# A change to a kernel

A Trainium2 kernel in Tile. Each change is traced through the code before it is run; then its result is given, and at the end why.

## The inputs

From the reference program:

~~~python
D_MODEL = 1024
BATCH = 1
SEQ = 1024
DEPTH = 1
CHUNK = 64
SGU_BLOCK = 128
SGU_WIDTH = D_MODEL
SGU_GROUPS = 8
SGU_GROUP_DIM = SGU_WIDTH // SGU_GROUPS
RWKV_HEAD = 64
RWKV_WIDTH = D_MODEL
RWKV_HEADS = RWKV_WIDTH // RWKV_HEAD
DECAY_LORA = max(32, int(round(1.8 * D_MODEL ** 0.5 / 32)) * 32)
ICLR_LORA = max(32, int(round(1.8 * D_MODEL ** 0.5 / 32)) * 32)
GATE_LORA = max(32, int(round(0.6 * D_MODEL ** 0.8 / 32)) * 32)
D_FF = int(round(8 * D_MODEL / 3 / 128)) * 128
CONV_WIDTH = 3
LN_EPS = 1e-5
GN_EPS = 64e-5
ALPHA = (2.0 * DEPTH) ** 0.25
BETA = (8.0 * DEPTH) ** -0.25
SHIFT_W = 3 * RWKV_WIDTH + DECAY_LORA + ICLR_LORA + GATE_LORA
IN_COLS = 2 * SGU_WIDTH + SHIFT_W + 2 * D_MODEL
IN_SPLITS = [SGU_WIDTH, 2 * SGU_WIDTH, 2 * SGU_WIDTH + SHIFT_W]
RWKV_SPLITS = [RWKV_WIDTH, 2 * RWKV_WIDTH, 3 * RWKV_WIDTH, 3 * RWKV_WIDTH + DECAY_LORA,
               3 * RWKV_WIDTH + DECAY_LORA + ICLR_LORA]
_first_inputs = setup_inputs
~~~

The reference program's inputs, by name, type and shape:

~~~text
x: float32 [1, 1024, 1024]
ln_in_g: float32 [1024]
ln_in_b: float32 [1024]
w_in: float32 [1, 1024, 7456]
b_gate: float32 [1, 2048]
mu_shift: float32 [1, 3360]
sgu_ln_g: float32 [1, 1024]
sgu_ln_b: float32 [1, 1024]
w_s: float32 [1, 8, 128, 128]
b_s: float32 [1, 8, 128]
w0: float32 [1, 1024]
w2: float32 [1, 64, 1024]
a0: float32 [1, 1024]
a2: float32 [1, 64, 1024]
g2: float32 [1, 160, 1024]
k_k: float32 [1, 1024]
k_a: float32 [1, 1024]
r_k: float32 [1, 16, 64]
lnx_g: float32 [1, 1024]
lnx_b: float32 [1, 1024]
w_o: float32 [1, 1024, 1024]
ln1_g: float32 [1, 1024]
ln1_b: float32 [1, 1024]
w_up: float32 [1, 1024, 5376]
conv_w: float32 [1, 3, 2688]
conv_b: float32 [1, 2688]
w_down: float32 [1, 2688, 1024]
ln2_g: float32 [1, 1024]
ln2_b: float32 [1, 1024]
~~~

## The kernel

This version passes the check below. Parts that the changes do not touch are left out, as marked.

~~~python
from contextlib import ExitStack
import numpy as np
import concourse.bass as bass
from concourse import mybir
from concourse._compat import with_exitstack
from concourse.masks import make_identity
F32 = mybir.dt.float32
F32R = mybir.dt.float32r
AF = mybir.ActivationFunctionType
ALU = mybir.AluOpType
AX = mybir.AxisListType
P = 128
D = 1024
S = 1024
HT = 512
KT = 8
NCH = 8
NPAIR = 8
FF = 2688
NF = FF // P
GRP = 3
ALPHA = 2.0 ** 0.25
LN_EPS = 1e-5
GN_EPS = 64e-5
DECAY_C = float(np.exp(-0.5))
C_W0, C_A0, C_KK, C_KA, C_RK, C_LG, C_LB = (8 * i for i in range(7))
C_BGA, C_BGB, C_MUR, C_MUK, C_MUV = (56 + 8 * i for i in range(5))
C_MUL = 96
C_CW = 99
C_CB = C_CW + 3 * NF
NPAR = C_CB + NF
T_U, T_V, T_R, T_K, T_VAL, T_L, T_GA, T_GB = 0, 8, 16, 24, 32, 40, 43, 51
@with_exitstack
def hybrid_block(ctx: ExitStack, tc, x, w_in, w_loc, pars, rows, bs, ws, w2a2, g2, w_o, w_up, w_dn, out):
    nc = tc.nc
    V, A, G, T = nc.vector, nc.scalar, nc.gpsimd, nc.tensor
    const = ctx.enter_context(tc.tile_pool(name="const", bufs=1))
    dram = ctx.enter_context(tc.tile_pool(name="dram", bufs=1, space=bass.MemoryType.DRAM))
    tiny = ctx.enter_context(tc.tile_pool(name="tiny", bufs=4))
    xl_d = dram.tile([KT, P, D], F32, name="xl_d")
    v_d = dram.tile([KT, P, KT, P], F32, name="v_d")
    m_d = dram.tile([KT, P, S], F32, name="m_d")
    a_d = [dram.tile([64, 1040], F32, name=f"a_d{i}") for i in range(2)]
    y_d = [dram.tile([64, 1040], F32, name=f"y_d{i}") for i in range(2)]
    x_d = [dram.tile([64, 1040], F32, name=f"x_d{i}") for i in range(2)]
    ident = const.tile([P, P], F32, name="ident")
    make_identity(nc, ident)
    par = const.tile([P, NPAR], F32, name="par")
    nc.sync.dma_start(par, pars)
    omu = const.tile([P, 27], F32, name="omu")
    V.tensor_scalar(omu, par[:, C_MUR:C_MUR + 27], -1.0, 1.0, ALU.mult, ALU.add)
    oka = const.tile([P, 8], F32, name="oka")
    V.tensor_scalar(oka, par[:, C_KA:C_KA + 8], -1.0, 1.0, ALU.mult, ALU.add)
    eps_ln = const.tile([P, 1], F32, name="eps_ln")
    G.memset(eps_ln, LN_EPS)
    eps_gn = const.tile([P, 1], F32, name="eps_gn")
    G.memset(eps_gn, GN_EPS)
    bones = const.tile([P, P], F32, name="bones")
# ... lines 59 to 61 left out
    cm = const.tile([P, P], F32, name="cm")
    V.scalar_tensor_tensor(cm, bones, -1.0 / 64.0, ident, ALU.mult, ALU.add)
    b2 = bones.rearrange("p (h c) -> p h c", h=2)[:, :, 0]
    tri = const.tile([P, P], F32, name="tri")
    G.memset(tri, 1.0)
    for q in range(2):
        rs = slice(64 * q, 64 * q + 64)
        G.affine_select(out=tri[rs, 0:64], in_=tri[rs, 0:64], pattern=[[1, 64]], compare_op=ALU.is_gt,
                        fill=0.0, base=0, channel_multiplier=-1)
        G.affine_select(out=tri[rs, 64:128], in_=tri[rs, 64:128], pattern=[[1, 64]], compare_op=ALU.is_ge,
                        fill=0.0, base=0, channel_multiplier=-1)
    msk1 = const.tile([P, 64], F32, name="msk1")
    msk2 = const.tile([P, 64], F32, name="msk2")
# ... lines 75 to 84 left out
        G.affine_select(out=msk1[o:o + 32, c:c + 16], in_=msk1[o:o + 32, c:c + 16], pattern=[[0, 16]],
                        compare_op=ALU.is_ge, fill=0.0, base=-16, channel_multiplier=1)
    smask = const.tile([P, HT], F32, name="smask")
    G.memset(smask, 1.0)
    G.memset(smask.rearrange("p (c t) -> p c t", t=64)[:, :, 0:1], 0.0)
    def rstd_of(var, eps, scale=1.0, n=1, tag="rs"):
        s = tiny.tile([P, n], F32, name="rs_s", tag=tag + "s")
        A.activation(s, var, AF.Sqrt, bias=eps, scale=scale)
        r = tiny.tile([P, n], F32, name="rs_r", tag=tag + "r")
        V.reciprocal(r, s)
        return r
    def layer_norm(dst, src, g_bc, b_bc):
        st = tiny.tile([P, 2, 6], F32, name="ln_st")
        for q in range(2):
            V.bn_stats(st[:, q, :], src[:, q * HT:(q + 1) * HT])
        mv = tiny.tile([P, 2], F32, name="ln_mv")
        V.bn_aggr(mv, st)
        r = rstd_of(mv[:, 1:2], eps_ln)
        V.tensor_scalar(dst, src, mv[:, 0:1], r, ALU.subtract, ALU.mult)
        V.tensor_tensor(dst, dst, g_bc, ALU.mult)
        G.tensor_tensor(dst, dst, b_bc, ALU.add)
    def split(hi, lo, raw, hi_eng="a", lo_eng="g"):
        if hi_eng == "a":
            A.copy(hi, raw)
        else:
            V.tensor_copy(hi, raw)
        (G if lo_eng == "g" else V).tensor_tensor(lo, raw, hi.bitcast(F32), ALU.subtract)
    def mm3(ps, lh, ll, rh, rl, first, last):
        T.matmul(ps, lh, rh, start=first, stop=False)
        T.matmul(ps, lh, rl, start=False, stop=False)
        T.matmul(ps, ll, rh, start=False, stop=last)
    st_t = ExitStack()
    tpool = st_t.enter_context(tc.tile_pool(name="tpool", bufs=1))
    xh = [tpool.tile([P, KT, HT], F32R, name=f"xh{h}") for h in range(2)]
    xlo = [tpool.tile([P, KT, HT], F32R, name=f"xlo{h}") for h in range(2)]
    with ExitStack() as st:
        ap = st.enter_context(tc.tile_pool(name="ap", bufs=1))
        aw = st.enter_context(tc.tile_pool(name="aw", bufs=3))
        ps_t = st.enter_context(tc.tile_pool(name="ps_ta", bufs=3, space=bass.MemoryType.PSUM))
        ps_v = st.enter_context(tc.tile_pool(name="ps_va", bufs=4, space=bass.MemoryType.PSUM))
        zrow = ap.tile([64, 1040], F32, name="zrow")
# ... lines 126 to 129 left out
        bc = [ap.tile([P, D], F32, name=f"bc{i}") for i in range(4)]
        for i in range(4):
            nc.scalar.dma_start(bc[i], rows[i:i + 1, :].partition_broadcast(P))
        wvh = [ap.tile([P, D], F32R, name=f"wvh{k}") for k in range(KT)]
        wvl = [ap.tile([P, D], F32R, name=f"wvl{k}") for k in range(KT)]
        for n in range(KT):
            h, off = n // 4, (n % 4) * P
            xt = aw.tile([P, D], F32, name="xt")
# ... lines 138 to 140 left out
            for q in range(2):
                pt = ps_t.tile([P, 4, P], F32, name="pt")
# ... lines 143 to 147 left out
        for k in range(KT):
            wr = aw.tile([P, D], F32, name="wvr")
            nc.sync.dma_start(wr, w_loc[k])
            split(wvh[k], wvl[k], wr, lo_eng="v" if k % 2 else "g")
        for n in range(KT):
            h, off = n // 4, (n % 4) * P
            vt = aw.tile([P, D], F32, name="vt")
            for j in range(2):
                pv = ps_v.tile([P, HT], F32, name="pv")
# ... lines 157 to 163 left out
    with ExitStack() as st:
        ep = st.enter_context
        lo_p = ep(tc.tile_pool(name="lora", bufs=1))
        wp = ep(tc.tile_pool(name="wp", bufs=2))
        fp = ep(tc.tile_pool(name="fp", bufs=6))
        b1 = ep(tc.tile_pool(name="b1", bufs=1))
        b2p = ep(tc.tile_pool(name="b2p", bufs=2))
        ivp = ep(tc.tile_pool(name="ivp", bufs=3))
        sm = ep(tc.tile_pool(name="sm", bufs=2))
        ps_m = ep(tc.tile_pool(name="ps_m", bufs=2, space=bass.MemoryType.PSUM))
        ps_p = ep(tc.tile_pool(name="ps_p", bufs=3, space=bass.MemoryType.PSUM))
        ps_c = ep(tc.tile_pool(name="ps_c", bufs=2, space=bass.MemoryType.PSUM))
        ps_y = ep(tc.tile_pool(name="ps_y", bufs=1, space=bass.MemoryType.PSUM))
        def load_w(t):
            wr = wp.tile([P, D], F32, name="wr", bufs=1)
            nc.sync.dma_start(wr, w_in[t])
            wh = wp.tile([P, D], F32R, name="wh")
            wl = wp.tile([P, D], F32R, name="wl")
            split(wh, wl, wr)
            return wh, wl
        def gemm(w, h, m=P):
            ps = ps_m.tile([P, HT], F32, name="ps")
            for k in range(KT):
                mm3(ps[0:m, :], w[0][:, k * P:k * P + m], w[1][:, k * P:k * P + m],
                    xh[h][:, k, :], xlo[h][:, k, :], k == 0, k == KT - 1)
            return ps
        def shifted(dst, ps, prev, mu, om, m=P):
            sh = b2p.tile([P, HT + 1], F32, name="sh")
            if prev is None:
                G.memset(sh[0:m, 0:1], 0.0)
            else:
                G.tensor_copy(sh[0:m, 0:1], prev[0:m, HT:HT + 1])
            A.mul(sh[0:m, 1:HT + 1], ps[0:m, :], mu[0:m])
            V.scalar_tensor_tensor(dst, ps[0:m, :], om[0:m], sh[0:m, 0:HT], ALU.mult, ALU.add)
            return sh
        wa = lo_p.tile([P, S], F32, name="wa")
        gd0 = lo_p.tile([P, S], F32, name="gd0")
        gd1 = lo_p.tile([32, S], F32, name="gd1")
        for i, (dst, m) in enumerate(((wa, P), (gd0, P), (gd1, 32))):
            w = load_w(T_L + i)
            prev = None
            for h in range(2):
                ps = gemm(w, h, m)
                sl = dst[:, h * HT:(h + 1) * HT]
                prev = shifted(sl, ps, prev, par[:, C_MUL + i:C_MUL + i + 1], omu[:, 24 + i:25 + i], m)
                if i == 0:
                    A.activation(sl[0:64], sl[0:64], AF.Tanh)
                else:
                    A.activation(sl, sl, AF.Sigmoid)
        gen = {}
        def stage_g(p):
            for nm, base, mc in (("k", T_K, 1), ("r", T_R, 0), ("v", T_VAL, 2)):
                w = load_w(base + p)
                prev = None
                for h in range(2):
                    ps = gemm(w, h)
                    dst = b2p.tile([P, HT], F32, name="t_" + nm)
                    prev = shifted(dst, ps, prev, par[:, C_MUR + 8 * mc + p:C_MUR + 8 * mc + p + 1],
                                   omu[:, 8 * mc + p:8 * mc + p + 1])
                    gen[nm, p, h] = dst
            l2 = b2p.tile([P, P], F32, name="l2")
            nc.sync.dma_start(l2, w2a2[:, p * P:(p + 1) * P])
            lg = b2p.tile([P, P], F32, name="lg")
            nc.sync.dma_start(lg, g2[0:P, p * P:(p + 1) * P])
            lg1 = b2p.tile([32, P], F32, name="lg1")
            nc.sync.dma_start(lg1, g2[P:160, p * P:(p + 1) * P])
            gen["lw", p] = (l2, lg, lg1)
        def c8(t):
            return t.rearrange("p (c t) -> p c t", t=64)
        HD = (slice(0, 64), slice(64, 128))
        def stage_prep(p, h):
            pc = lambda base: par[:, base + p:base + p + 1]
            l2, lg, lg1 = gen["lw", p]
            hs = slice(h * HT, (h + 1) * HT)
            r, k, v = gen["r", p, h], gen["k", p, h], gen["v", p, h]
            psw = ps_p.tile([P, HT], F32, name="pp")
            T.matmul(psw, l2[0:64, :], wa[0:64, hs], start=True, stop=True)
            sg = fp.tile([P, HT], F32, name="f")
            A.activation(sg, psw, AF.Sigmoid, bias=pc(C_W0))
            psa = ps_p.tile([P, HT], F32, name="pp")
            T.matmul(psa, l2[64:128, :], wa[64:128, hs], start=True, stop=True)
            a = fp.tile([P, HT], F32, name="f")
            A.activation(a, psa, AF.Sigmoid, bias=pc(C_A0))
            cs = fp.tile([P, HT], F32, name="f")
            V.tensor_tensor_scan(cs, smask, sg, 0.0, ALU.mult, ALU.add)
            gam = b2p.tile([P, NCH, 65], F32, name="gam")
            G.memset(gam[:, :, 0:1], 1.0)
            A.activation(gam[:, :, 1:65], c8(cs), AF.Exp, scale=-DECAY_C)
            gin = fp.tile([P, HT], F32, name="f")
            A.activation(gin, cs, AF.Exp, scale=DECAY_C)
            sq = fp.tile([P, HT], F32, name="f")
            A.activation(sq, k, AF.Square, scale=pc(C_KK))
            pk = ps_p.tile([P, HT], F32, name="pp")
            for i in range(4):
                T.matmul(pk[:, 2 * i:2 * i + 2], sq[:, i * P:(i + 1) * P], b2, start=True, stop=True)
            mx = tiny.tile([P, 8], F32, name="mx")
            V.tensor_scalar_max(mx, pk[:, 0:8], 1e-24)
            sr = tiny.tile([P, 8], F32, name="sr")
            A.activation(sr, mx, AF.Sqrt)
            rn = tiny.tile([P, 8], F32, name="rn")
            V.reciprocal(rn, sr)
            prn = ps_p.tile([P, HT], F32, name="pp")
            for i in range(4):
                for hd in range(2):
                    T.matmul(prn[HD[hd], i * P:(i + 1) * P], rn[:, 2 * i + hd:2 * i + hd + 1].to_broadcast([P, 64]),
                             ident, start=True, stop=True)
            kkn = fp.tile([P, HT], F32, name="f")
            V.scalar_tensor_tensor(kkn, k, pc(C_KK), prn, ALU.mult, ALU.mult)
            ar = [b2p.tile([P, NCH, 2, 64], F32, name=f"ar{hd}") for hd in range(2)]
            bk = b1.tile([P, NCH, 2, 64], F32, name="bk")
            t1 = fp.tile([P, HT], F32, name="f")
            V.tensor_tensor(t1, kkn, a, ALU.mult)
            t2 = fp.tile([P, HT], F32, name="f")
            V.tensor_scalar(t2, a, pc(C_KA), oka[:, p:p + 1], ALU.mult, ALU.add)
            kh = fp.tile([P, HT], F32, name="f")
            V.tensor_tensor(kh, t2, k, ALU.mult)
            for hd in range(2):
                rs = HD[hd]
                V.scalar_tensor_tensor(ar[hd][rs, :, 0, :], c8(kkn)[rs], -1.0, gam[rs, :, 0:64], ALU.mult, ALU.mult)
                V.tensor_tensor(ar[hd][rs, :, 1, :], c8(r)[rs], gam[rs, :, 1:65], ALU.mult)
                V.tensor_tensor(bk[rs, :, hd, :], c8(t1)[rs], c8(gin)[rs], ALU.mult)
                V.tensor_tensor(bk[rs, :, 1 - hd, :], c8(kh)[rs], c8(gin)[rs], ALU.mult)
            bo = fp.tile([P, HT], F32, name="f")
            V.scalar_tensor_tensor(bo, r, pc(C_RK), kh, ALU.mult, ALU.mult)
            psb = ps_p.tile([P, HT], F32, name="pp")
            T.matmul(psb, bones, bo, start=True, stop=True)
            bv = b2p.tile([P, HT], F32, name="bv")
            V.tensor_tensor(bv, psb, v, ALU.mult)
            nb = b2p.tile([P, NCH, 2, 64], F32, name="nb")
            for hd in range(2):
                rs = HD[hd]
                ot = HD[1 - hd]
                for q in range(2):
                    pg = ps_p.tile([P, 4, 2, 64], F32, name="pp")
# ... lines 298 to 302 left out
                    V.tensor_tensor(nb[rs, cc, :, :], pg[rs], tb[rs], ALU.mult)
                    V.tensor_tensor(ar[hd][ot, cc, :, :], pg[ot], tb[ot], ALU.mult)
            bkt = b1.tile([P, NCH, P], F32, name="bkt")
            for q in range(2):
                pb = ps_p.tile([P, 4, P], F32, name="pp")
                for c in range(4):
                    T.transpose(pb[:, c, :], bk[:, 4 * q + c, :, :], ident)
                A.copy(bkt[:, 4 * q:4 * q + 4, :], pb)
            sv = [b1.tile([P, NCH, 64], F32, name=f"sv{hd}") for hd in range(2)]
            uv = [b1.tile([P, NCH, 64], F32, name=f"uv{hd}") for hd in range(2)]
            pv = ps_p.tile([P, NCH, 64], F32, name="pp")
# ... lines 314 to 317 left out
            for hd in range(2):
                ot = HD[1 - hd]
                A.copy(sv[hd][ot], pv[ot])
                V.tensor_copy(uv[hd][ot], pv[ot])
            i = h
            av = a_d[i].rearrange("(h c b) e -> h c (b e)", h=2, c=NCH)[:, :, 0:4096]
            for hd in range(2):
                nc.sync.dma_start(av[hd].rearrange("c (s t) -> s c t", t=64), nb[HD[hd], :, 0, :])
            da = b1.tile([64, 16, 16], F32, name="da")
            nc.sync.dma_start(da, a_d[i][:, 0:1024].rearrange("u (s t) -> u s t", t=64)[:, :, 0:16])
            yd = b1.tile([64, 16, 16], F32, name="yd")
            E = V
            E.tensor_copy(yd, da)
            E.memset(yd.rearrange("u s t -> u (s t)")[:, 0:256:17], 1.0)
            for s in range(1, 15):
                n = 15 - s
                tm = b1.tile([64, 64], F32, name="tm", bufs=2)
# ... lines 335 to 338 left out
            xd = b1.tile([64, 16, 16], F32, name="xd")
            E.tensor_copy(xd, yd.rearrange("u s t -> u t s"))
            y1 = ivp.tile([P, NCH, 64], F32, name="iv")
            x1 = ivp.tile([P, NCH, 64], F32, name="iv")
            for src, dd, dst in ((yd, y_d[i], y1), (xd, x_d[i], x1)):
                nc.sync.dma_start(dd[:, 0:1024].rearrange("u (s t) -> u s t", t=64)[:, :, 0:16], src)
                dv = dd.rearrange("(h c b) e -> h c (b e)", h=2, c=NCH)[:, :, 0:4096]
                for hd in range(2):
                    nc.sync.dma_start(dst[HD[hd]], dv[hd].rearrange("c (s t) -> s c t", t=64))
            def prod(lhs, rhs):
                pr = ps_p.tile([P, NCH, 64], F32, name="pp")
                for c in range(NCH):
                    for rs in HD:
                        T.matmul(pr[rs, c, :], lhs[rs, c], rhs[rs, c], start=True, stop=True)
                return pr
            def mb(m):
                return m.unsqueeze(1).to_broadcast([P, NCH, 64])
            a0 = nb[:, :, 0, :]
            r1 = ivp.tile([P, NCH, 64], F32, name="iv")
            V.tensor_tensor(r1, prod(a0, x1), mb(msk1), ALU.mult)
            x2, y2 = x1, y1
            px2 = prod(y1, r1)
            py2 = prod(r1, y1)
            V.tensor_tensor(x2, px2, x1, ALU.add)
            V.tensor_tensor(y2, py2, y1, ALU.add)
            r2 = ivp.tile([P, NCH, 64], F32, name="iv")
            V.tensor_tensor(r2, prod(a0, x2), mb(msk2), ALU.mult)
            y3 = b2p.tile([P, NCH, 64], F32, name="y3")
            V.tensor_tensor(y3, prod(r2, y2), y2, ALU.add)
            gen["u", p, h] = (ar, bkt, sv, uv, nb, y3, gam, bv)
        carry = {}
        def stage_chain(p, h):
            ar, bkt, sv, uv, nb, y3, gam, bv = gen["u", p, h]
# ... lines 372 to 377 left out
            py = ps_y.tile([P, NCH, 64], F32, name="py")
            for c in range(NCH):
                lastc = h == 1 and c == NCH - 1
                px = ps_c.tile([P, 64], F32, name="pc")
                for hd in range(2):
                    T.matmul(px[HD[hd], :], ar[hd][:, c, 0, :], sv[hd][:, c, :], start=True, stop=True)
                xs = sm.tile([P, 64], F32, name="xs")
# ... lines 385 to 387 left out
                if not lastc:
                    sgm = sm.tile([P, 64], F32, name="sgm")
# ... lines 390 to 392 left out
                pu = ps_c.tile([P, 64], F32, name="pc")
                for rs in HD:
                    T.matmul(pu[rs, :], y3[rs, c, :], xs[rs, :], start=True, stop=True)
                V.tensor_copy(uv[0][HD[0], c, :], pu[HD[0], :])
                A.copy(uv[1][HD[1], c, :], pu[HD[1], :])
                if not lastc:
                    pst = ps_c.tile([P, 64], F32, name="pc")
                    for hd in range(2):
                        T.matmul(pst[HD[hd], :], bkt[:, c, HD[hd]], uv[hd][:, c, :], start=True, stop=True)
                    if c == NCH - 1:
                        cr = sm.tile([P, 64], F32, name="cr", bufs=1)
# ... lines 404 to 410 left out
                for hd in range(2):
                    rs = HD[hd]
                    T.matmul(py[rs, c, :], nb[rs, c, 1, :], uv[hd][rs, c, :], start=False, stop=True)
            l2, lg, lg1 = gen["lw", p]
            pc = lambda base: par[:, base + p:base + p + 1]
            hs = slice(h * HT, (h + 1) * HT)
            yq = fp.tile([P, NCH, 64], F32, name="f")
            A.activation(yq, py, AF.Square)
            ssq = tiny.tile([P, NCH], F32, name="ssq")
            V.tensor_reduce(ssq, yq, AX.X, ALU.add)
            rg = rstd_of(ssq, eps_gn, scale=1.0 / 64.0, n=NCH, tag="gn")
            yn = fp.tile([P, NCH, 64], F32, name="f")
            V.tensor_tensor(yn, py, rg.unsqueeze(2).to_broadcast([P, NCH, 64]), ALU.mult)
            pt = ps_p.tile([P, HT], F32, name="pp")
            for c in range(NCH):
                for rs in HD:
                    T.matmul(pt[rs, c * 64:c * 64 + 64], yn[rs, c, :], ident[rs, rs], start=True, stop=True)
            yf = fp.tile([P, HT], F32, name="f")
            A.activation(yf, pt, AF.Identity, bias=pc(C_LB), scale=pc(C_LG))
            G.tensor_tensor(yf, yf, bv, ALU.add)
            psg = ps_p.tile([P, HT], F32, name="pp")
            T.matmul(psg, lg, gd0[:, hs], start=True, stop=False)
            T.matmul(psg, lg1, gd1[:, hs], start=False, stop=True)
            yb = b2p.tile([P, HT], F32, name="yb", bufs=3)
            V.tensor_tensor(yb, yf, psg, ALU.mult)
            gen["yb", p, h] = yb
        def stage_sgu(p):
            wst = b1.tile([P, P], F32, name="wst")
            nc.scalar.dma_start(wst, ws[p])
            bsb = b1.tile([P, P], F32, name="bsb")
            nc.scalar.dma_start(bsb, bs[p:p + 1, :].partition_broadcast(P))
            pw = ps_p.tile([P, P], F32, name="pp")
            T.transpose(pw, wst, ident)
            wsT = b1.tile([P, P], F32, name="wst")
            A.copy(wsT[0:64, :], pw[0:64, :])
            A.copy(wsT[64:128, 64:128], pw[64:128, 64:128])
            G.memset(wsT[64:128, 0:64], 0.0)
            wu = load_w(T_U + p)
            gus = []
            for h in range(2):
                vt = fp.tile([P, 4, P], F32, name="f")
                nc.scalar.dma_start(vt, v_d[p][:, 4 * h:4 * h + 4, :])
                pz = ps_p.tile([P, 4, P], F32, name="pp")
                for n in range(4):
                    T.matmul(pz[:, n, :], vt[:, n, :], wsT, start=True, stop=True)
                zt = fp.tile([P, 4, P], F32, name="f")
                V.tensor_tensor(zt, pz, bsb.unsqueeze(1).to_broadcast([P, 4, P]), ALU.add)
                pu = gemm(wu, h)
                gu = b2p.tile([P, HT], F32, name="gu")
                A.activation(gu, pu, AF.Gelu)
                G.tensor_tensor(gu, gu, zt.rearrange("p n c -> p (n c)"), ALU.mult)
                gus.append(gu)
            wg = load_w(T_GA + p)
            for h in range(2):
                pg = gemm(wg, h)
                ga = fp.tile([P, HT], F32, name="f")
                A.activation(ga, pg, AF.Sigmoid, bias=par[:, C_BGA + p:C_BGA + p + 1])
                V.tensor_tensor(gus[h], gus[h], ga, ALU.mult)
            wb = load_w(T_GB + p)
            for h in range(2):
                pb = gemm(wb, h)
                gb = fp.tile([P, HT], F32, name="f")
                A.activation(gb, pb, AF.Sigmoid, bias=par[:, C_BGB + p:C_BGB + p + 1])
                G.tensor_tensor(gb, gb, gen["yb", p, h], ALU.mult)
                V.tensor_tensor(gus[h], gus[h], gb, ALU.add)
                nc.scalar.dma_start(m_d[p][:, h * HT:(h + 1) * HT], gus[h])
        stage_g(0)
        stage_prep(0, 0)
        for p in range(NPAIR):
            stage_chain(p, 0)
            stage_prep(p, 1)
            if p + 1 < NPAIR:
                stage_g(p + 1)
            if p > 0:
                stage_sgu(p - 1)
            stage_chain(p, 1)
            if p + 1 < NPAIR:
                stage_prep(p + 1, 0)
        stage_sgu(NPAIR - 1)
    st_t.close()
    xp = ctx.enter_context(tc.tile_pool(name="xp", bufs=1))
    x1h = [xp.tile([P, KT, HT], F32R, name=f"x1h{h}") for h in range(2)]
    x1l = [xp.tile([P, KT, HT], F32R, name=f"x1l{h}") for h in range(2)]
    acc = [xp.tile([P, D], F32, name=f"acc{n}") for n in range(KT)]
    with ExitStack() as st:
        ep = st.enter_context
        wo = ep(tc.tile_pool(name="wo", bufs=1))
        ow = ep(tc.tile_pool(name="ow", bufs=2))
        ps_o = ep(tc.tile_pool(name="ps_o", bufs=4, space=bass.MemoryType.PSUM))
        ps_t = ep(tc.tile_pool(name="ps_to", bufs=3, space=bass.MemoryType.PSUM))
        bc = [wo.tile([P, D], F32, name=f"bo{i}") for i in range(2)]
# ... lines 502 to 504 left out
        for k in range(KT):
            wr = ow.tile([P, D], F32, name="wor")
            nc.sync.dma_start(wr, w_o[k * P:(k + 1) * P, :])
            woh.append(wo.tile([P, D], F32R, name=f"woh{k}"))
            wol.append(wo.tile([P, D], F32R, name=f"wol{k}"))
            split(woh[k], wol[k], wr, lo_eng="v" if k % 2 else "g")
        for n in range(KT):
            h, off = n // 4, (n % 4) * P
            mr = ow.tile([P, KT, P], F32, name="wor")
            nc.sync.dma_start(mr, m_d[:, :, n * P:(n + 1) * P].rearrange("k p t -> p k t"))
            mh = ow.tile([P, KT, P], F32R, name="mh")
            ml = ow.tile([P, KT, P], F32R, name="ml")
            split(mh, ml, mr, lo_eng="v")
            nc.scalar.dma_start(acc[n], xl_d[n])
            for j in range(2):
                js = slice(j * HT, (j + 1) * HT)
                po = ps_o.tile([P, HT], F32, name="po")
# ... lines 522 to 525 left out
            for q in range(2):
                pt = ps_t.tile([P, 4, P], F32, name="pt2")
# ... lines 528 to 532 left out
    with ExitStack() as st:
        ep = st.enter_context
        fw = ep(tc.tile_pool(name="fw", bufs=2))
        fs = ep(tc.tile_pool(name="fs", bufs=2))
        hp = ep(tc.tile_pool(name="hp", bufs=GRP + 1))
        ps_u = ep(tc.tile_pool(name="ps_u", bufs=4, space=bass.MemoryType.PSUM))
        ps_d = ep(tc.tile_pool(name="ps_d", bufs=4, space=bass.MemoryType.PSUM))
        b2c = [fs.tile([P, D], F32, name=f"bf{i}", bufs=1) for i in range(2)]
        for i in range(2):
            nc.scalar.dma_start(b2c[i], rows[6 + i:7 + i, :].partition_broadcast(P))
        def load2(src, bufs):
            wr = fw.tile([P, D], F32, name="wr2")
            nc.sync.dma_start(wr, src)
            wh = fw.tile([P, D], F32R, name=f"fh{bufs}", bufs=bufs)
            wl = fw.tile([P, D], F32R, name=f"fl{bufs}", bufs=bufs)
            split(wh, wl, wr)
            return wh, wl
        def up(w, h):
            ps = ps_u.tile([P, HT], F32, name="pu")
            for k in range(KT):
                mm3(ps, w[0][:, k * P:(k + 1) * P], w[1][:, k * P:(k + 1) * P],
                    x1h[h][:, k, :], x1l[h][:, k, :], k == 0, k == KT - 1)
            return ps
        for g in range(NF // GRP):
            hh, hl, wd = [], [], []
            for f in range(g * GRP, (g + 1) * GRP):
                wg = load2(w_up[f], 2)
                wv = load2(w_up[NF + f], 2)
                th = hp.tile([P, S], F32R, name="th")
                tl = hp.tile([P, S], F32R, name="tl")
                gb = fs.tile([P, S + 2], F32, name="gb", bufs=1)
                G.memset(gb[:, 0:2], 0.0)
                cw = lambda i: par[:, C_CW + i * NF + f:C_CW + i * NF + f + 1]
                for h in range(2):
# ... lines 567 to 569 left out
                    t0 = fs.tile([P, HT], F32, name="t0")
# ... lines 571 to 581 left out
            for n in range(KT):
                ns = slice(n * P, (n + 1) * P)
                for j in range(2):
                    js = slice(j * HT, (j + 1) * HT)
                    po = ps_d.tile([P, HT], F32, name="pd")
# ... lines 587 to 592 left out
                if g == NF // GRP - 1:
                    layer_norm(acc[n], acc[n], b2c[0], b2c[1])
                    nc.sync.dma_start(out[n * P:(n + 1) * P, :], acc[n])
def _col_tiles(w):
    k, c = w.shape
    n = (c + P - 1) // P
    if n * P != c:
        w = np.concatenate([w, np.zeros((k, n * P - c), w.dtype)], 1)
    return np.ascontiguousarray(w.reshape(k // P, P, n, P).transpose(2, 1, 0, 3).reshape(n, P, (k // P) * P))
def _cols(v):
    v = np.asarray(v).reshape(-1)
    n = (v.size + P - 1) // P
    v = np.concatenate([v, np.zeros(n * P - v.size, v.dtype)])
    return v.reshape(n, P).T
def _layout(inp):
    g = {k: np.asarray(v) for k, v in inp.items()}
    w_in = g["w_in"][0]
    sh = w_in[:, 2048:5408]
    parts = [w_in[:, 0:1024], w_in[:, 1024:2048], sh[:, 0:1024], sh[:, 1024:2048], sh[:, 2048:3072],
             sh[:, 3072:3360], w_in[:, 5408:6432], w_in[:, 6432:7456]]
    mu = g["mu_shift"][0]
    cw = g["conv_w"][0]
    pars = [g["w0"], g["a0"], g["k_k"], g["k_a"], g["r_k"], g["lnx_g"], g["lnx_b"], g["b_gate"],
            mu, cw[0], cw[1], cw[2], g["conv_b"]]
    rows = [g["ln_in_g"], g["ln_in_b"], g["sgu_ln_g"][0], g["sgu_ln_b"][0], g["ln1_g"][0], g["ln1_b"][0],
            g["ln2_g"][0], g["ln2_b"][0]]
    c = np.ascontiguousarray
    return [
        c(g["x"][0]),
        c(np.concatenate([_col_tiles(c(q)) for q in parts], 0)),
        c(parts[1].reshape(KT, P, D)),
        c(np.concatenate([_cols(q) for q in pars], 1)),
        c(np.stack(rows)),
        c(g["b_s"][0]),
        c(g["w_s"][0]),
        c(np.concatenate([g["w2"][0], g["a2"][0]], 0)),
        c(g["g2"][0]),
        c(g["w_o"][0]),
        _col_tiles(c(g["w_up"][0])),
        c(g["w_down"][0]),
    ]
def kernel(**inputs):
# ... lines 635 to 637 left out
    nc = _bacc.Bacc("TRN2", target_bir_lowering=False, num_devices=1)
    arrays, args = {}, []
    for i, a in enumerate(_layout(inputs)):
        arrays[f"in_{i}_dram"] = a
        args.append(nc.dram_tensor(f"in_{i}_dram", a.shape, mybir.dt.from_np(a.dtype), kind="ExternalInput").ap())
    args.append(nc.dram_tensor("out_0_dram", (S, D), F32, kind="ExternalOutput").ap())
# ... lines 644 to 648 left out
~~~

## The check

Each version is built for the chip and then run in the instruction-level simulator with its race detector on. The run must end, and the outputs must be finite and agree with the reference within bounds. A version can fail by a data race, a semaphore race, a deadlock, NaN or inf, wrong values, a read of memory that it has not written, or a refusal by the build. The simulator fills memory that was never written with NaN and refuses most reads of bytes that still belong to an earlier tile. Tile gives a tile its slot at its first write; tiles of one tag take their slots in the order in which the code first writes them, while other ready work may be reordered; a deadlock over slots is found when the kernel is built.

## Change 1, to the kernel above

~~~diff
--- before.py
+++ after.py
@@ -31,7 +31,7 @@
 NPAR = C_CB + NF
 T_U, T_V, T_R, T_K, T_VAL, T_L, T_GA, T_GB = 0, 8, 16, 24, 32, 40, 43, 51
 @with_exitstack
-def hybrid_block(ctx: ExitStack, tc, x, w_in, w_loc, pars, rows, bs, ws, w2a2, g2, w_o, w_up, w_dn, out):
+def hybrid_block(ctx: ExitStack, tc, x, w_in, w_loc, pars, rows, bs, ws, lor, w_o, w_up, w_dn, out):
     nc = tc.nc
     V, A, G, T = nc.vector, nc.scalar, nc.gpsimd, nc.tensor
     const = ctx.enter_context(tc.tile_pool(name="const", bufs=1))
@@ -84,7 +84,7 @@
         c = o % 64
         G.affine_select(out=msk1[o:o + 32, c:c + 16], in_=msk1[o:o + 32, c:c + 16], pattern=[[0, 16]],
                         compare_op=ALU.is_ge, fill=0.0, base=-16, channel_multiplier=1)
-    smask = const.tile([P, HT], F32, name="smask")
+    smask = const.tile([P, P], F32, name="smask")
     G.memset(smask, 1.0)
     G.memset(smask.rearrange("p (c t) -> p c t", t=64)[:, :, 0:1], 0.0)
     def rstd_of(var, eps, scale=1.0, n=1, tag="rs"):
@@ -165,15 +165,16 @@
         ep = st.enter_context
         lo_p = ep(tc.tile_pool(name="lora", bufs=1))
         wp = ep(tc.tile_pool(name="wp", bufs=2))
-        fp = ep(tc.tile_pool(name="fp", bufs=6))
+        fp = ep(tc.tile_pool(name="fp", bufs=2))
         b1 = ep(tc.tile_pool(name="b1", bufs=1))
         b2p = ep(tc.tile_pool(name="b2p", bufs=2))
-        ivp = ep(tc.tile_pool(name="ivp", bufs=3))
         sm = ep(tc.tile_pool(name="sm", bufs=2))
         ps_m = ep(tc.tile_pool(name="ps_m", bufs=2, space=bass.MemoryType.PSUM))
         ps_p = ep(tc.tile_pool(name="ps_p", bufs=3, space=bass.MemoryType.PSUM))
         ps_c = ep(tc.tile_pool(name="ps_c", bufs=2, space=bass.MemoryType.PSUM))
         ps_y = ep(tc.tile_pool(name="ps_y", bufs=1, space=bass.MemoryType.PSUM))
+        def ftile(tag="f"):
+            return fp.tile([P, HT], F32, name=tag, tag=tag, bufs={"f": 5, "ff": 2, "fs": 2}[tag])
         def load_w(t):
             wr = wp.tile([P, D], F32, name="wr", bufs=1)
             nc.sync.dma_start(wr, w_in[t])
@@ -188,29 +189,38 @@
                     xh[h][:, k, :], xlo[h][:, k, :], k == 0, k == KT - 1)
             return ps
         def shifted(dst, ps, prev, mu, om, m=P):
-            sh = b2p.tile([P, HT + 1], F32, name="sh")
+            sh = b1.tile([P, HT + 1], F32, name="sh")
             if prev is None:
                 G.memset(sh[0:m, 0:1], 0.0)
             else:
-                G.tensor_copy(sh[0:m, 0:1], prev[0:m, HT:HT + 1])
+                G.tensor_copy(sh[0:m, 0:1], prev[0:m, :])
             A.mul(sh[0:m, 1:HT + 1], ps[0:m, :], mu[0:m])
             V.scalar_tensor_tensor(dst, ps[0:m, :], om[0:m], sh[0:m, 0:HT], ALU.mult, ALU.add)
-            return sh
+            if prev is not None:
+                return None
+            cr = tiny.tile([P, 1], F32, name="shc")
+            G.tensor_copy(cr[0:m, :], sh[0:m, HT:HT + 1])
+            return cr
         wa = lo_p.tile([P, S], F32, name="wa")
         gd0 = lo_p.tile([P, S], F32, name="gd0")
-        gd1 = lo_p.tile([32, S], F32, name="gd1")
-        for i, (dst, m) in enumerate(((wa, P), (gd0, P), (gd1, 32))):
+        gd1 = lo_p.tile([64, HT], F32, name="gd1")
+        for i, (dst, m) in enumerate(((wa, P), (gd0, P), (None, 32))):
             w = load_w(T_L + i)
             prev = None
             for h in range(2):
                 ps = gemm(w, h, m)
-                sl = dst[:, h * HT:(h + 1) * HT]
+                sl = ftile()[0:32, :] if dst is None else dst[:, h * HT:(h + 1) * HT]
                 prev = shifted(sl, ps, prev, par[:, C_MUL + i:C_MUL + i + 1], omu[:, 24 + i:25 + i], m)
                 if i == 0:
                     A.activation(sl[0:64], sl[0:64], AF.Tanh)
                 else:
                     A.activation(sl, sl, AF.Sigmoid)
+                if dst is None:
+                    nc.scalar.dma_start(gd1[32 * h:32 * h + 32, :], sl)
         gen = {}
+        HD = (slice(0, 64), slice(64, 128))
+        def c8(t):
+            return t.rearrange("p (c t) -> p c t", t=64)
         def stage_g(p):
             for nm, base, mc in (("k", T_K, 1), ("r", T_R, 0), ("v", T_VAL, 2)):
                 w = load_w(base + p)
@@ -221,37 +231,31 @@
                     prev = shifted(dst, ps, prev, par[:, C_MUR + 8 * mc + p:C_MUR + 8 * mc + p + 1],
                                    omu[:, 8 * mc + p:8 * mc + p + 1])
                     gen[nm, p, h] = dst
-            l2 = b2p.tile([P, P], F32, name="l2")
-            nc.sync.dma_start(l2, w2a2[:, p * P:(p + 1) * P])
-            lg = b2p.tile([P, P], F32, name="lg")
-            nc.sync.dma_start(lg, g2[0:P, p * P:(p + 1) * P])
-            lg1 = b2p.tile([32, P], F32, name="lg1")
-            nc.sync.dma_start(lg1, g2[P:160, p * P:(p + 1) * P])
-            gen["lw", p] = (l2, lg, lg1)
-        def c8(t):
-            return t.rearrange("p (c t) -> p c t", t=64)
-        HD = (slice(0, 64), slice(64, 128))
-        def stage_prep(p, h):
+            lw = b2p.tile([P, 3, P], F32, name="lw")
+            nc.sync.dma_start(lw, lor[p])
+            gen["lw", p] = lw
+        def stage_a(p, h):
             pc = lambda base: par[:, base + p:base + p + 1]
-            l2, lg, lg1 = gen["lw", p]
+            lw = gen["lw", p]
             hs = slice(h * HT, (h + 1) * HT)
             r, k, v = gen["r", p, h], gen["k", p, h], gen["v", p, h]
             psw = ps_p.tile([P, HT], F32, name="pp")
-            T.matmul(psw, l2[0:64, :], wa[0:64, hs], start=True, stop=True)
-            sg = fp.tile([P, HT], F32, name="f")
-            A.activation(sg, psw, AF.Sigmoid, bias=pc(C_W0))
+            T.matmul(psw, lw[0:64, 0, :], wa[0:64, hs], start=True, stop=True)
+            cs = ftile()
+            A.activation(cs, psw, AF.Sigmoid, bias=pc(C_W0))
             psa = ps_p.tile([P, HT], F32, name="pp")
-            T.matmul(psa, l2[64:128, :], wa[64:128, hs], start=True, stop=True)
-            a = fp.tile([P, HT], F32, name="f")
+            T.matmul(psa, lw[64:128, 0, :], wa[64:128, hs], start=True, stop=True)
+            a = ftile()
             A.activation(a, psa, AF.Sigmoid, bias=pc(C_A0))
-            cs = fp.tile([P, HT], F32, name="f")
-            V.tensor_tensor_scan(cs, smask, sg, 0.0, ALU.mult, ALU.add)
+            for i in range(4):
+                ss = slice(i * P, (i + 1) * P)
+                V.tensor_tensor_scan(cs[:, ss], smask, cs[:, ss], 0.0, ALU.mult, ALU.add)
             gam = b2p.tile([P, NCH, 65], F32, name="gam")
             G.memset(gam[:, :, 0:1], 1.0)
             A.activation(gam[:, :, 1:65], c8(cs), AF.Exp, scale=-DECAY_C)
-            gin = fp.tile([P, HT], F32, name="f")
+            gin = ftile()
             A.activation(gin, cs, AF.Exp, scale=DECAY_C)
-            sq = fp.tile([P, HT], F32, name="f")
+            sq = ftile()
             A.activation(sq, k, AF.Square, scale=pc(C_KK))
             pk = ps_p.tile([P, HT], F32, name="pp")
             for i in range(4):
@@ -267,28 +271,21 @@
                 for hd in range(2):
                     T.matmul(prn[HD[hd], i * P:(i + 1) * P], rn[:, 2 * i + hd:2 * i + hd + 1].to_broadcast([P, 64]),
                              ident, start=True, stop=True)
-            kkn = fp.tile([P, HT], F32, name="f")
-            V.scalar_tensor_tensor(kkn, k, pc(C_KK), prn, ALU.mult, ALU.mult)
             ar = [b2p.tile([P, NCH, 2, 64], F32, name=f"ar{hd}") for hd in range(2)]
             bk = b1.tile([P, NCH, 2, 64], F32, name="bk")
-            t1 = fp.tile([P, HT], F32, name="f")
+            kkn = ftile()
+            V.scalar_tensor_tensor(kkn, k, pc(C_KK), prn, ALU.mult, ALU.mult)
+            t1 = ftile()
             V.tensor_tensor(t1, kkn, a, ALU.mult)
-            t2 = fp.tile([P, HT], F32, name="f")
-            V.tensor_scalar(t2, a, pc(C_KA), oka[:, p:p + 1], ALU.mult, ALU.add)
-            kh = fp.tile([P, HT], F32, name="f")
-            V.tensor_tensor(kh, t2, k, ALU.mult)
+            V.tensor_scalar(a, a, pc(C_KA), oka[:, p:p + 1], ALU.mult, ALU.add)
+            V.tensor_tensor(a, a, k, ALU.mult)
+            kh = a
             for hd in range(2):
                 rs = HD[hd]
-                V.scalar_tensor_tensor(ar[hd][rs, :, 0, :], c8(kkn)[rs], -1.0, gam[rs, :, 0:64], ALU.mult, ALU.mult)
-                V.tensor_tensor(ar[hd][rs, :, 1, :], c8(r)[rs], gam[rs, :, 1:65], ALU.mult)
+                G.tensor_tensor(ar[hd][rs, :, 1, :], c8(r)[rs], gam[rs, :, 1:65], ALU.mult)
                 V.tensor_tensor(bk[rs, :, hd, :], c8(t1)[rs], c8(gin)[rs], ALU.mult)
                 V.tensor_tensor(bk[rs, :, 1 - hd, :], c8(kh)[rs], c8(gin)[rs], ALU.mult)
-            bo = fp.tile([P, HT], F32, name="f")
-            V.scalar_tensor_tensor(bo, r, pc(C_RK), kh, ALU.mult, ALU.mult)
-            psb = ps_p.tile([P, HT], F32, name="pp")
-            T.matmul(psb, bones, bo, start=True, stop=True)
-            bv = b2p.tile([P, HT], F32, name="bv")
-            V.tensor_tensor(bv, psb, v, ALU.mult)
+                V.scalar_tensor_tensor(ar[hd][rs, :, 0, :], c8(kkn)[rs], -1.0, gam[rs, :, 0:64], ALU.mult, ALU.mult)
             nb = b2p.tile([P, NCH, 2, 64], F32, name="nb")
             for hd in range(2):
                 rs = HD[hd]
@@ -302,14 +299,18 @@
                     cc = slice(4 * q, 4 * q + 4)
                     V.tensor_tensor(nb[rs, cc, :, :], pg[rs], tb[rs], ALU.mult)
                     V.tensor_tensor(ar[hd][ot, cc, :, :], pg[ot], tb[ot], ALU.mult)
-            bkt = b1.tile([P, NCH, P], F32, name="bkt")
+            i = h
+            av = a_d[i].rearrange("(h c b) e -> h c (b e)", h=2, c=NCH)[:, :, 0:4096]
+            for hd in range(2):
+                nc.sync.dma_start(av[hd].rearrange("c (s t) -> s c t", t=64), nb[HD[hd], :, 0, :])
+            bkt = b2p.tile([P, NCH, P], F32, name="bkt")
             for q in range(2):
                 pb = ps_p.tile([P, 4, P], F32, name="pp")
                 for c in range(4):
                     T.transpose(pb[:, c, :], bk[:, 4 * q + c, :, :], ident)
                 A.copy(bkt[:, 4 * q:4 * q + 4, :], pb)
-            sv = [b1.tile([P, NCH, 64], F32, name=f"sv{hd}") for hd in range(2)]
-            uv = [b1.tile([P, NCH, 64], F32, name=f"uv{hd}") for hd in range(2)]
+            sv = [b2p.tile([P, NCH, 64], F32, name=f"sv{hd}") for hd in range(2)]
+            uv = [b2p.tile([P, NCH, 64], F32, name=f"uv{hd}") for hd in range(2)]
             pv = ps_p.tile([P, NCH, 64], F32, name="pp")
             for c in range(NCH):
                 for hd in range(2):
@@ -319,10 +320,16 @@
                 ot = HD[1 - hd]
                 A.copy(sv[hd][ot], pv[ot])
                 V.tensor_copy(uv[hd][ot], pv[ot])
+            bo = ftile()
+            V.scalar_tensor_tensor(bo, r, pc(C_RK), kh, ALU.mult, ALU.mult)
+            psb = ps_p.tile([P, HT], F32, name="pp")
+            T.matmul(psb, bones, bo, start=True, stop=True)
+            bv = b2p.tile([P, HT], F32, name="bv", bufs=3)
+            V.tensor_tensor(bv, psb, v, ALU.mult)
+            gen["u", p, h] = (ar, bkt, sv, uv, nb, gam, bv)
+        def stage_b(p, h):
+            nb = gen["u", p, h][4]
             i = h
-            av = a_d[i].rearrange("(h c b) e -> h c (b e)", h=2, c=NCH)[:, :, 0:4096]
-            for hd in range(2):
-                nc.sync.dma_start(av[hd].rearrange("c (s t) -> s c t", t=64), nb[HD[hd], :, 0, :])
             da = b1.tile([64, 16, 16], F32, name="da")
             nc.sync.dma_start(da, a_d[i][:, 0:1024].rearrange("u (s t) -> u s t", t=64)[:, :, 0:16])
             yd = b1.tile([64, 16, 16], F32, name="yd")
@@ -338,9 +345,9 @@
                 E.tensor_tensor(yd[:, 0:s, s + 1:16], yd[:, 0:s, s + 1:16], tv, ALU.add)
             xd = b1.tile([64, 16, 16], F32, name="xd")
             E.tensor_copy(xd, yd.rearrange("u s t -> u t s"))
-            y1 = ivp.tile([P, NCH, 64], F32, name="iv")
-            x1 = ivp.tile([P, NCH, 64], F32, name="iv")
-            for src, dd, dst in ((yd, y_d[i], y1), (xd, x_d[i], x1)):
+            y1 = b1.tile([P, NCH, 64], F32, name="iy")
+            x1 = b1.tile([P, NCH, 64], F32, name="ix")
+            for src, dd, dst in ((xd, x_d[i], x1), (yd, y_d[i], y1)):
                 nc.sync.dma_start(dd[:, 0:1024].rearrange("u (s t) -> u s t", t=64)[:, :, 0:16], src)
                 dv = dd.rearrange("(h c b) e -> h c (b e)", h=2, c=NCH)[:, :, 0:4096]
                 for hd in range(2):
@@ -354,21 +361,21 @@
             def mb(m):
                 return m.unsqueeze(1).to_broadcast([P, NCH, 64])
             a0 = nb[:, :, 0, :]
-            r1 = ivp.tile([P, NCH, 64], F32, name="iv")
+            r1 = b1.tile([P, NCH, 64], F32, name="ir")
             V.tensor_tensor(r1, prod(a0, x1), mb(msk1), ALU.mult)
-            x2, y2 = x1, y1
             px2 = prod(y1, r1)
             py2 = prod(r1, y1)
-            V.tensor_tensor(x2, px2, x1, ALU.add)
-            V.tensor_tensor(y2, py2, y1, ALU.add)
-            r2 = ivp.tile([P, NCH, 64], F32, name="iv")
-            V.tensor_tensor(r2, prod(a0, x2), mb(msk2), ALU.mult)
+            V.tensor_tensor(x1, px2, x1, ALU.add)
+            V.tensor_tensor(y1, py2, y1, ALU.add)
+            r2 = b1.tile([P, NCH, 64], F32, name="ir")
+            V.tensor_tensor(r2, prod(a0, x1), mb(msk2), ALU.mult)
             y3 = b2p.tile([P, NCH, 64], F32, name="y3")
-            V.tensor_tensor(y3, prod(r2, y2), y2, ALU.add)
-            gen["u", p, h] = (ar, bkt, sv, uv, nb, y3, gam, bv)
+            V.tensor_tensor(y3, prod(r2, y1), y1, ALU.add)
+            gen["y3", p, h] = y3
         carry = {}
         def stage_chain(p, h):
-            ar, bkt, sv, uv, nb, y3, gam, bv = gen["u", p, h]
+            ar, bkt, sv, uv, nb, gam, bv = gen["u", p, h]
+            y3 = gen["y3", p, h]
             for hd in range(2):
                 rs = HD[hd]
                 if h == 0:
@@ -394,7 +401,7 @@
                 for rs in HD:
                     T.matmul(pu[rs, :], y3[rs, c, :], xs[rs, :], start=True, stop=True)
                 V.tensor_copy(uv[0][HD[0], c, :], pu[HD[0], :])
-                A.copy(uv[1][HD[1], c, :], pu[HD[1], :])
+                V.tensor_copy(uv[1][HD[1], c, :], pu[HD[1], :])
                 if not lastc:
                     pst = ps_c.tile([P, 64], F32, name="pc")
                     for hd in range(2):
@@ -411,27 +418,30 @@
                 for hd in range(2):
                     rs = HD[hd]
                     T.matmul(py[rs, c, :], nb[rs, c, 1, :], uv[hd][rs, c, :], start=False, stop=True)
-            l2, lg, lg1 = gen["lw", p]
+            yq = ftile("ff")
+            A.activation(yq, py.rearrange("p c t -> p (c t)"), AF.Square)
+            ssq = tiny.tile([P, NCH], F32, name="ssq")
+            V.tensor_reduce(ssq, c8(yq), AX.X, ALU.add)
+            rg = rstd_of(ssq, eps_gn, scale=1.0 / 64.0, n=NCH, tag="gn")
+            yn = ftile("ff")
+            V.tensor_tensor(c8(yn), py, rg.unsqueeze(2).to_broadcast([P, NCH, 64]), ALU.mult)
+            gen["yn", p, h] = c8(yn)
+        def stage_fin(p, h):
+            yn, lw, bv = gen["yn", p, h], gen["lw", p], gen["u", p, h][6]
             pc = lambda base: par[:, base + p:base + p + 1]
             hs = slice(h * HT, (h + 1) * HT)
-            yq = fp.tile([P, NCH, 64], F32, name="f")
-            A.activation(yq, py, AF.Square)
-            ssq = tiny.tile([P, NCH], F32, name="ssq")
-            V.tensor_reduce(ssq, yq, AX.X, ALU.add)
-            rg = rstd_of(ssq, eps_gn, scale=1.0 / 64.0, n=NCH, tag="gn")
-            yn = fp.tile([P, NCH, 64], F32, name="f")
-            V.tensor_tensor(yn, py, rg.unsqueeze(2).to_broadcast([P, NCH, 64]), ALU.mult)
             pt = ps_p.tile([P, HT], F32, name="pp")
             for c in range(NCH):
                 for rs in HD:
                     T.matmul(pt[rs, c * 64:c * 64 + 64], yn[rs, c, :], ident[rs, rs], start=True, stop=True)
-            yf = fp.tile([P, HT], F32, name="f")
+            yf = ftile("ff")
             A.activation(yf, pt, AF.Identity, bias=pc(C_LB), scale=pc(C_LG))
             G.tensor_tensor(yf, yf, bv, ALU.add)
             psg = ps_p.tile([P, HT], F32, name="pp")
-            T.matmul(psg, lg, gd0[:, hs], start=True, stop=False)
-            T.matmul(psg, lg1, gd1[:, hs], start=False, stop=True)
-            yb = b2p.tile([P, HT], F32, name="yb", bufs=3)
+            T.matmul(psg, lw[:, 1, :], gd0[:, hs], start=True, stop=False)
+            o = 32 * h
+            T.matmul(psg, lw[o:o + 32, 2, :], gd1[o:o + 32, :], start=False, stop=True, tile_position=(o, 0))
+            yb = b2p.tile([P, HT], F32, name="yb")
             V.tensor_tensor(yb, yf, psg, ALU.mult)
             gen["yb", p, h] = yb
         def stage_sgu(p):
@@ -439,53 +449,61 @@
             nc.scalar.dma_start(wst, ws[p])
             bsb = b1.tile([P, P], F32, name="bsb")
             nc.scalar.dma_start(bsb, bs[p:p + 1, :].partition_broadcast(P))
-            pw = ps_p.tile([P, P], F32, name="pp")
+            pw = ps_m.tile([P, P], F32, name="ps")
             T.transpose(pw, wst, ident)
             wsT = b1.tile([P, P], F32, name="wst")
             A.copy(wsT[0:64, :], pw[0:64, :])
             A.copy(wsT[64:128, 64:128], pw[64:128, 64:128])
             G.memset(wsT[64:128, 0:64], 0.0)
-            wu = load_w(T_U + p)
             gus = []
             for h in range(2):
-                vt = fp.tile([P, 4, P], F32, name="f")
+                vt = fp.tile([P, 4, P], F32, name="fv", bufs=1)
                 nc.scalar.dma_start(vt, v_d[p][:, 4 * h:4 * h + 4, :])
-                pz = ps_p.tile([P, 4, P], F32, name="pp")
+                pz = ps_m.tile([P, 4, P], F32, name="ps")
                 for n in range(4):
                     T.matmul(pz[:, n, :], vt[:, n, :], wsT, start=True, stop=True)
-                zt = fp.tile([P, 4, P], F32, name="f")
-                V.tensor_tensor(zt, pz, bsb.unsqueeze(1).to_broadcast([P, 4, P]), ALU.add)
+                gu = b2p.tile([P, HT], F32, name="gu")
+                V.tensor_tensor(gu.rearrange("p (n c) -> p n c", c=P), pz,
+                                bsb.unsqueeze(1).to_broadcast([P, 4, P]), ALU.add)
+                gus.append(gu)
+            wu = load_w(T_U + p)
+            for h in range(2):
                 pu = gemm(wu, h)
-                gu = b2p.tile([P, HT], F32, name="gu")
-                A.activation(gu, pu, AF.Gelu)
-                G.tensor_tensor(gu, gu, zt.rearrange("p n c -> p (n c)"), ALU.mult)
-                gus.append(gu)
+                tu = ftile("fs")
+                A.activation(tu, pu, AF.Gelu)
+                G.tensor_tensor(gus[h], gus[h], tu, ALU.mult)
             wg = load_w(T_GA + p)
             for h in range(2):
                 pg = gemm(wg, h)
-                ga = fp.tile([P, HT], F32, name="f")
+                ga = ftile("fs")
                 A.activation(ga, pg, AF.Sigmoid, bias=par[:, C_BGA + p:C_BGA + p + 1])
                 V.tensor_tensor(gus[h], gus[h], ga, ALU.mult)
             wb = load_w(T_GB + p)
             for h in range(2):
                 pb = gemm(wb, h)
-                gb = fp.tile([P, HT], F32, name="f")
+                gb = ftile("fs")
                 A.activation(gb, pb, AF.Sigmoid, bias=par[:, C_BGB + p:C_BGB + p + 1])
                 G.tensor_tensor(gb, gb, gen["yb", p, h], ALU.mult)
                 V.tensor_tensor(gus[h], gus[h], gb, ALU.add)
                 nc.scalar.dma_start(m_d[p][:, h * HT:(h + 1) * HT], gus[h])
+        NU = 2 * NPAIR
         stage_g(0)
-        stage_prep(0, 0)
-        for p in range(NPAIR):
-            stage_chain(p, 0)
-            stage_prep(p, 1)
-            if p + 1 < NPAIR:
-                stage_g(p + 1)
-            if p > 0:
+        stage_a(0, 0)
+        stage_b(0, 0)
+        stage_a(0, 1)
+        stage_g(1)
+        for u in range(NU):
+            p, h = divmod(u, 2)
+            stage_chain(p, h)
+            if u + 1 < NU:
+                stage_b(*divmod(u + 1, 2))
+            if u + 2 < NU:
+                stage_a(*divmod(u + 2, 2))
+            if h == 0 and p > 0:
                 stage_sgu(p - 1)
-            stage_chain(p, 1)
-            if p + 1 < NPAIR:
-                stage_prep(p + 1, 0)
+            stage_fin(p, h)
+            if h == 1 and p + 2 < NPAIR:
+                stage_g(p + 2)
         stage_sgu(NPAIR - 1)
     st_t.close()
     xp = ctx.enter_context(tc.tile_pool(name="xp", bufs=1))
@@ -617,6 +635,8 @@
     rows = [g["ln_in_g"], g["ln_in_b"], g["sgu_ln_g"][0], g["sgu_ln_b"][0], g["ln1_g"][0], g["ln1_b"][0],
             g["ln2_g"][0], g["ln2_b"][0]]
     c = np.ascontiguousarray
+    lor = np.stack([np.concatenate([g["w2"][0], g["a2"][0]], 0), g["g2"][0][0:P],
+                    np.tile(g["g2"][0][P:160], (4, 1))])
     return [
         c(g["x"][0]),
         c(np.concatenate([_col_tiles(c(q)) for q in parts], 0)),
@@ -625,8 +645,7 @@
         c(np.stack(rows)),
         c(g["b_s"][0]),
         c(g["w_s"][0]),
-        c(np.concatenate([g["w2"][0], g["a2"][0]], 0)),
-        c(g["g2"][0]),
+        c(lor.reshape(3, P, NPAIR, P).transpose(2, 1, 0, 3)),
         c(g["w_o"][0]),
         _col_tiles(c(g["w_up"][0])),
         c(g["w_down"][0]),
@@ -635,7 +654,7 @@
     import concourse.bacc as _bacc
     import concourse.tile as _tile
     from concourse.bass_utils import run_bass_kernel_spmd as _run
-    nc = _bacc.Bacc("TRN2", target_bir_lowering=False, num_devices=1)
+    nc = _bacc.Bacc("TRN2", target_bir_lowering=False, num_devices=1, dynamic_dma_scratch_size=1024)
     arrays, args = {}, []
     for i, a in enumerate(_layout(inputs)):
         arrays[f"in_{i}_dram"] = a
~~~

### Trace

1. Hunks in order.
- Signature: `w2a2, g2` become one input `lor`.
- `smask` shrinks from [P, 512] to [P, 128].
- Pools: `ivp` removed; `ftile` with tags "f" (5 slots), "ff" (2), "fs" (2).
- `shifted`: `sh` moves to `b1` (1 slot); carry in tiny tile "shc"; `gd1` becomes [64, 512], filled by DMA from an "f" tile.
- `stage_g`: one tile `lw` [P, 3, P], 2 slots.
- `stage_prep` becomes `stage_a`: in-place scan, `a` reused as `kh`, one `ar` write on GpSimd, `bkt`/`sv`/`uv` to 2 slots, `bv` 3 slots.
- `stage_b`: tags "iy", "ix", "ir" in `b1`.
- `stage_chain`: `pu` copy to VectorE; `yq`, `yn` on "ff".
- `stage_fin`: `yf` on "ff", `tile_position=(o, 0)`, `yb` down to 2 slots.
- `stage_sgu`: `pw`, `pz` to `ps_m` tag "ps"; "fv" 1 slot; "fs".
- New schedule loop; host `lor`; `dynamic_dma_scratch_size=1024`.
Parts of kernel, stage_chain and stage_prep are left out and are not guessed at.

2. Code order. Prologue: g(0), a(0,0), b(0,0), a(0,1), g(1). u=0: chain(0,0), b(0,1), a(1,0), fin(0,0). u=1: chain(0,1), b(1,0), a(1,1), fin(0,1), g(2). u=2: chain(1,0), b(1,1), a(2,0), sgu(0), fin(1,0). u=13: chain(6,1), b(7,0), a(7,1), fin(6,1). u=15: chain(7,1), fin(7,1), then sgu(7). Every `gen` key is set before use: a(2,0) follows g(2), sgu(0) follows fin(0,1).

3. Does `sh` with one slot cycle? For h=0, `G.tensor_copy(cr[0:m, :], sh[0:m, HT:HT + 1])` copies the carry out. For h=1 the new `sh` reads `cr`, not the old `sh`. The old tile releases after the scalar_tensor_tensor and that copy, neither of which needs the new tile. Column 0 and columns 1:513 are both written before their reads.

4. `gd1` and `lor`. `lor` is stacked [3, 128, 1024], reshaped to (3, P, 8, P) and transposed to [pair, row, 3, col], so `lor[p]` is [P, 3, P]. Plane 2 tiles g2 rows 128:160 four times, so `lw[32:64, 2, :]` holds the same 32 rows as `lw[0:32, 2, :]`. `gd1[32:64]` gets half h=1 through `nc.scalar.dma_start`. For h=1 both operands start at partition 32 and the output at partition 0, which matches `tile_position=(32, 0)`. The Trainium skill, page "PSUM — Partial Sum Buffer", warns that writes from different row tiles into one bank can collide. The second `psg` matmul (rows 32:64) overlaps the rows of the first (0:128), so this is a possible late risk only.

5. Scan. `smask` has zeros at columns 0 and 64. Each 128-column slice starts on a chunk boundary with initial value 0.0, so the four scans give the former result. Output and input are the same slice of `cs`.

6. Tag "f", 5 slots, in `stage_a`: cs, a, gin, sq, kkn, t1, bo.
- t1 is the sixth tile. It needs cs or sq free: cs's last readers are the two Exp activations, and sq frees after the `pk` matmuls.
- bo is the seventh and takes the other slot.
- The next a(...) finds every earlier tile released by reads inside the earlier stage.
No cycle forms. `t1` reads `a` before `V.tensor_scalar(a, a, ...)` overwrites it, and Tile orders that write after the read.

7. Two-slot tags across stages.
- "ar", "nb", "bkt", "sv", "uv", "gam": a(u+2) needs the tiles of u released. chain(u) and b(u) are earlier in the code and need nothing from a(u+2).
- `bv`: a(u+2) comes before fin(u), so u, u+1 and u+2 are live together, and 3 slots suffice.
- `lw`: g(p+2) follows fin(p,1), the last reader of lw(p).
- "t_k", "t_r", "t_v": g(1) follows a(0,1), g(2) follows a(1,1).
- `yb`: fin(1,0) needs yb(0,0), read by sgu(0) just before it.
- "ir": r2 waits for r1, whose readers `px2` and `py2` do not need r2.
All of these close.

8. Tag "ff", 2 slots, order of first writes: yq0, yn0, yf0, yq1, and so on.
- yn0 takes the second slot and depends on yq0 through `rg`.
- yf0 needs yq0 free, which happens after the `tensor_reduce`.
- yq1 needs yn0 free, which happens after the `pt` matmuls of fin(0,0). These need a "pp" slot, freed by a(1,0), which depends on chain(0,0) only.
The chain runs forward.

9. Tag "wst", 1 slot in `b1`, names both `wst` and `wsT`. `wst` is released after `T.transpose(pw, wst, ident)`. `wsT` is then written from `pw`. For the next p, `wst` waits for the `pz` matmuls. `pw` is now on "ps" with 2 slots: pw, pz0, pz1, then the gemms. pw frees after the two copies. pz0 frees after its add into gu0, which needs a "gu" slot that the previous sgu's `m_d` DMA frees. "fv" vt1 waits for the pz0 matmuls. `pw` at 512 B and `pz` at 2048 B fit one bank. PSUM stays at 2+3+2+1 = 8 banks.

10. Does the `pu` copy change add a hazard? Both halves are now read by VectorE, so one engine pair on that bank disappears. The new `G.tensor_tensor(ar[hd][rs, :, 1, :], ...)` has SBUF operands only, all starting on the same partition `rs`.

11. SBUF, bytes per partition in the middle block.
- tpool: 4 × 16384 = 65536.
- lora: 4096 + 4096 + 2048 = 10240.
- wp: 4096 + 4 × 4096 = 20480.
- fp: (5+2+2+1) × 2048 = 20480.
- b1: sh 2080, bk 4096, da/yd/xd 3072, tm 512, iy/ix/ir 6144, wst 512, bsb 512, total 16928.
- b2p: t_k/r/v 12288, lw 3072, gam 2 × 2080 = 4160, ar 16384, nb 8192, bkt 8192, sv 8192, uv 8192, bv 6144, y3 4096, yb 4096, gu 4096, total 87104.
- sm: xs 512, sgm 512, cr 256, total 1280 as printed.
- const: ident, bones, cm, tri, smask 2560; par 183 × 4 = 732, padded to 736; omu 128; oka and eps 96; masks 512; total 4032.
- tiny, 4 slots of 32 B: mx, sr, rn, ssq, rss, rsr, gns, gnr, ln_mv, shc give 1280; ln_st 4 × 64 = 256; total 1536.
The sum is 65536 + 10240 + 20480 + 20480 + 16928 + 87104 + 1280 + 4032 + 1536 = 227616.

12. The limit. The Trainium skill, page "SBUF — State Buffer", gives 224 KiB = 229376 B active per partition, less the descriptor scratch. With the default 16 KiB scratch, about 212,800 B would be too little. With `dynamic_dma_scratch_size=1024` the limit is about 228,200, which leaves about 600 B. No printed DMA is issued from GpSimd, so the small scratch is not loaded. Any tile declared in unprinted lines of these pools would come out of that margin. One candidate is a `cr` tag per head. The count assumes 32 B padding per tile.

13. Weighing. No slot cycle, unwritten read or index error appears in the printed lines. The riskiest item is space: 227616 B against about 228,200 B, closed by `dynamic_dma_scratch_size=1024` with about 600 B to spare, so a refusal at build is the first alternative. Next comes the `psg` row-tile matmul, whose operands match `tile_position=(o, 0)`. The forecast is that the version passes, with a narrow margin on SBUF.

Verdict before the run: it passes the check (chance of passing: 57 in 100).

### Result

The version passed the check.

## Why change 1 passed

A near version failed with a data race:

~~~text
PsumBankConflict: PSUM bank conflict (core 0): PE WRITE(pp_2518) and the earlier PE WRITE(pp_2518) both use PSUM bank 2, partitions 0-31, and nothing orders them: the earlier instruction is PE instruction #1406 and engine PE is only synchronized with PE instructions through #1387. PSUM collision: two Tensor Engine matmuls from different row tiles (stationary operands at SBUF partitions 0 and 32, tiling mode 32x128) write the same PSUM bank quadrant (partitions 0-127 and 0-127) without ordering. The PE array runs different row tiles of one tiling mode concurrently; on trn2 this is NRT error 1004 (PSUM_COLLISION) at 4 or more fp32 columns per matmul and silently wrong sums at 1-2 columns.
[cut]
~~~

From that version to this one:

~~~diff
--- before.py
+++ after.py
@@ -204,5 +204,5 @@
         wa = lo_p.tile([P, S], F32, name="wa")
         gd0 = lo_p.tile([P, S], F32, name="gd0")
-        gd1 = lo_p.tile([P, 256], F32, name="gd1")
+        gd1 = lo_p.tile([64, HT], F32, name="gd1")
         for i, (dst, m) in enumerate(((wa, P), (gd0, P), (None, 32))):
             w = load_w(T_L + i)
@@ -217,7 +217,5 @@
                     A.activation(sl, sl, AF.Sigmoid)
                 if dst is None:
-                    for q in range(2):
-                        o = 32 * (2 * h + q)
-                        nc.scalar.dma_start(gd1[o:o + 32, :], sl[:, 256 * q:256 * q + 256])
+                    nc.scalar.dma_start(gd1[32 * h:32 * h + 32, :], sl)
         gen = {}
         HD = (slice(0, 64), slice(64, 128))
@@ -442,8 +440,6 @@
             psg = ps_p.tile([P, HT], F32, name="pp")
             T.matmul(psg, lw[:, 1, :], gd0[:, hs], start=True, stop=False)
-            for q in range(2):
-                o = 32 * (2 * h + q)
-                T.matmul(psg[:, 256 * q:256 * q + 256], lw[o:o + 32, 2, :], gd1[o:o + 32, :], start=False, stop=q == 1,
-                         tile_position=(o, 0))
+            o = 32 * h
+            T.matmul(psg, lw[o:o + 32, 2, :], gd1[o:o + 32, :], start=False, stop=True, tile_position=(o, 0))
             yb = b2p.tile([P, HT], F32, name="yb")
             V.tensor_tensor(yb, yf, psg, ALU.mult)
~~~

The tightest place is the accumulation into `psg` in `stage_fin`, a [P, 512] fp32 tile that fills one bank. The rule comes from the Trainium skill, page "PSUM — Partial Sum Buffer": different row tiles may not write one bank at the same time, and software must order them. The message agrees and narrows it to row tiles "of one tiling mode".

The near version looped `for q in range(2)` with `o = 32 * (2 * h + q)`. At h=0 this issues two 32-row matmuls with stationary operands at partitions 0 and 32, into columns 0:256 and 256:512 of the same bank. That matches the message: partitions 0 and 32, mode 32x128, both writes to `pp_2518`, bank 2. Disjoint columns did not separate them.

This version sets `o = 32 * h` and lays out `gd1` as `[64, HT]`, so each half is one 32-row matmul over all 512 columns. Each `stage_fin` call takes a new `psg` tile, and that tile receives only one 32-row write. The write before it, `lw[:, 1, :]`, uses all 128 rows and includes the rows the second one uses. The simulator accepted that pair. On the chip it was not run.

The trace in hindsight. The forecast was right. Steps 4 and 11–12 decided it. Step 4 named the row-tile hazard on `psg` but left it as "a possible late risk only"; what keeps two row tiles "of one tiling mode" from writing that bank is one 32-row matmul per `psg` tile. Step 11 recounts correctly: with `bufs=2` for `tm` the `b1` items sum to 16928, and the overall sum is 227616. Step 8 is too narrow where it says that a(1,0) "depends on chain(0,0) only": a(1,0) also reads the tiles of g(1) and takes "pp" slots after b(0,1). Both come earlier in the code, so its conclusion holds. Step 12's margin of about 600 B rested on left-out lines adding no more than that and on an assumed 32 B padding. The pass settles that SBUF fits and that no slot cycle forms on "f", "ff", `sh`, `bv` or `yb`.

To carry over. When a change adds a matmul with `tile_position` into a PSUM tile, count the matmuls from different row tiles that write that bank. Two 32-row tiles of one tiling mode that write one bank quadrant with nothing ordering them collide even on disjoint columns.
